# A change to a kernel

A Trainium2 kernel in raw Bass. Each change is traced through the code before it is run; then its result is given, and at the end why.

## The inputs

From the reference program:

~~~python
D_MODEL = 2048
BATCH = 1
SEQ = 256
DEPTH = 1
MIX_WIDTH = D_MODEL
POOL_WIDTH = MIX_WIDTH // 2
RWKV_WIDTH = MIX_WIDTH - POOL_WIDTH
POOL_WINDOWS = (2, 4, 8, 16)
N_POOL_GROUPS = len(POOL_WINDOWS)
POOL_GROUP = POOL_WIDTH // N_POOL_GROUPS
HEAD_SIZE = 64
N_RWKV_HEADS = RWKV_WIDTH // HEAD_SIZE
D_DECAY_LORA = 64
D_AAA_LORA = 64
D_MV_LORA = 32
D_GATE_LORA = 160
D_FF = 4 * D_MODEL
D_PLE = 256
NORM_EPS = 1e-6
GN_EPS = 64e-5
SHIFT_WIDTH = 3 * RWKV_WIDTH + D_DECAY_LORA + D_AAA_LORA + D_GATE_LORA
IN_WIDTH = POOL_WIDTH + SHIFT_WIDTH
GLA_HEADS = 4
GLA_DK = D_MODEL // 16
GLA_DV = D_MODEL // 8
GLA_GATE_RANK = 16
GLA_GATE_TAU = 16.0
GLA_CHUNK = 64
CONV_WIDTH = 4
NSA_HEADS = 8
NSA_KV_HEADS = 2
NSA_GROUP = NSA_HEADS // NSA_KV_HEADS
NSA_HEAD_DIM = 128
CMP_BLOCK = 32
CMP_STRIDE = 16
CMP_HIDDEN = 128
SEL_BLOCK = 64
SEL_TOPK = 16
WINDOW = 512
Q_BLOCK = 128
D_FF_2 = -(-8 * D_MODEL // (3 * 256)) * 256
EPS = 1e-6
NEG = -1e30
GLA_QK = GLA_HEADS * GLA_DK
def setup_inputs(seed=0):
    out = dict(first_inputs(seed))
    for name, value in second_inputs(seed + 1).items():
        if name != "x":
            out[name + "_2"] = value
    return out
def setup_inputs(seed=0):
    import zlib
    import numpy as np
    out = dict(_drawn_inputs(seed))
    spreads = {}
    factors = {'attn_norm': 3.089,
     'k_k': 6.054,
     'gn_g': 6.863,
     'gn_b': 6.575,
     'mlp_norm': 2.685,
     'ple_norm': 174.383,
     'attn_norm_g_2': 4.241,
     'gla_gate_w2_2': 3.24,
     'gla_gate_b_2': 64.0,
     'gla_norm_g_2': 6.719,
     'nsa_q_norm_g_2': 8.0,
     'nsa_kc_norm_g_2': 200.0,
     'nsa_ks_norm_g_2': 26.646,
     'nsa_kw_norm_g_2': 23.585,
     'cmp_k_pos_2': 8.0,
     'cmp_v_pos_2': 22.983,
     'ffn_norm_g_2': 12.669}
    for name, (base, spread) in spreads.items():
        noise = np.random.default_rng([zlib.crc32(name.encode()), seed]).standard_normal(out[name].shape)
        drawn = base * np.exp(spread * noise) if base else spread * noise
        out[name] = __import__('jax').numpy.asarray(drawn.astype(out[name].dtype))
    for name, factor in factors.items():
        out[name] = (out[name] * factor).astype(out[name].dtype)
    return out
~~~

## The kernel

This version passes the check below. Parts that the changes do not touch are left out, as marked.

~~~python
from contextlib import ExitStack
import numpy as np
import concourse.bass as bass
from concourse import mybir
F32 = mybir.dt.float32
ALU = mybir.AluOpType
ACT = mybir.ActivationFunctionType
AX = mybir.AxisListType.X
P = 128
T = 256
TT = T // P
D = 2048
KT = D // P
# ... lines 14 to 59 left out
    parts, at = constants(), 0
# ... lines 61 to 76 left out
SIGNALS = """
    w_used const_loaded zeroed rows_loaded norm_turned waup_loaded gup_loaded y_ready x_loaded sum_step
    out_stored w_low x_low rms_placed side_turned z_copied x1_low in_low head_sums wa_ready kk_squared head_acts
# ... lines 80 to 87 left out
    w_high x0_loaded x1_loaded n1_dve n1_act x1_high in_high wag_shifted lc_ready sd_ready gn_var gn_root
# ... lines 89 to 93 left out
def build(nc, inp, consts, out):
    ctx = ExitStack()
    places = {}
    def sbuf(name, shape, *r32_places):
        t = ctx.enter_context(nc.sbuf_tensor(name, shape, F32))
        at = nc.sbuf_base - 4 * int(np.prod(shape[1:]))
        places[name] = [(c, n, nc.alloc_sbuf_tensor_at(f"{name}_r{c}", [P, n], mybir.dt.float32r, offset=at + 4 * c))
                        for c, n in r32_places]
        return t
    def r32(ap, early=False):
        end = ap.offset + sum((n - 1) * step for step, n in list(ap.ap)[1:])
        known = places[ap.tensor.name]
        if ap.tensor.name == "arena":
            known = known[-EARLY:] if early else known[:-EARLY]
        for c, n, t in known:
            if c <= ap.offset and end < c + n:
                return bass.AP(tensor=t, offset=ap.offset - c, ap=[[n, P]] + [list(d) for d in ap.ap][1:])
    def high_of(ap, early=False):
        return r32(ap, early).bitcast(F32)
    xs = sbuf("xs", [P, TT, D])
    actT = sbuf("actT", [P, KT, T], (0, KT * T))
    ring = sbuf("ring", [P, 2, KT * CW], *((2048 * j, 2048) for j in range(8)))
# ... lines 116 to 125 stand in the diff
    R32_AT += [(SWL_AT, 56 * KT)]
    R32_AT += [(at // 8 * 8, n + 8) for at, n in ((Z_AT, 2048), (GA_AT, 2048))]
    EARLY = 2
    arena = sbuf("arena", [P, NA], *R32_AT)
    PS = ctx.enter_context(nc.psum_tensor("PS", [P, 8, 512], F32))
    S = {n: ctx.enter_context(nc.semaphore(n)) for n in SIGNALS.split()}
    def con(name):
        at, n = CONST_AT[name]
        return cst[:, at:at + n]
    def col(name, i=0):
        return pcol[:, COL[name] + i:COL[name] + i + 1]
    def split(v, dims):
        if len(dims) == 2:
            return v.rearrange("p (a b) -> p a b", a=dims[0])
        if len(dims) == 3:
            return v.rearrange("p (a b c) -> p a b c", a=dims[0], b=dims[1])
        if len(dims) == 4:
            return v.rearrange("p (a b c d) -> p a b c d", a=dims[0], b=dims[1], c=dims[2])
        return v
    def area(at, *dims):
        n = int(np.prod(dims))
        assert at + n <= NA, (at, dims)
        return split(arena[:, at:at + n], dims)
# ... lines 149 to 160 left out
    def unit_at(s, j):
        return ring[:, s, 2048 * j:2048 * (j + 1)]
    def half_at(s, q):
        return ring[:, s, 1024 * q:1024 * (q + 1)]
    def slot(s):
        return ring[:, s, :].rearrange("p (k n) -> p k n", k=KT)
    LO, HI = slice(0, C), slice(C, P)
    HALF = [LO, HI]
    ss, ms, sq, rs = (small[:, 2 * i:2 * i + 2] for i in range(4))
    gnm, gnv, gns = (small[:, 8 + 16 * i:24 + 16 * i] for i in range(3))
# ... lines 171 to 182 left out
    wag = area(AR_AT, KT, 288)
# ... lines 184 to 191 left out
    XH1, XL1 = ([unit_at(0, 2 * i + h).rearrange("p (k t) -> p k t", k=8) for h in range(2)] for i in range(2))
# ... lines 193 to 200 left out
    omu = small[:, 8:32]
# ... lines 202 to 208 left out
    bonus = zr
    Ytok = area(16 * ZW, TT, RW)
    waup = xflat[:, 0:RW]
    PW = T + 16
    ZP = xflat[:, RW:RW + HM * PW].rearrange("p (m t) -> p m t", m=HM)
    PB = [xflat[:, RW + HM * PW + i * PW:RW + HM * PW + (i + 1) * PW] for i in range(2)]
    SD = [area(SD_AT, HM, C), ring[:, 1, 0:HM * C].rearrange("p (m i) -> p m i", m=HM)]
    DIF = VM
    GT = area(B + 2048, HM, T)
    XN1 = area(B, TT, D)
    gain1 = small[:, 64:80]
    RB1 = area(AR_AT + 5632, T)
    chunk_sums = small[:, 56:64].rearrange("p (t c) -> p t c", t=TT)
    gain4 = small[:, 64:80]
    scaled_sums = small[:, 80:88].rearrange("p (t c) -> p t c", t=TT)
    rs_fin, rs_n4, rs_sq, rs_gate, rs_n5, scaled_ss = (small[:, 88 + 2 * i:90 + 2 * i] for i in range(6))
    SQ_AT = 26000
    square_out = area(SQ_AT, CW)
    diagonal = area(SQ_AT, TT, P)
    RB = con("levels")[:, 0:T]
    frow = area(25088, P)[0:16]
# ... lines 230 to 236 stand in the diff
    RQ = [area(8240 + 1024 * b, 4, T) for b in range(2)]
    pproj = area(8240, 4, 2, CW)
    ptok = area(AR_AT + 8192, TT, 256)
    pT = area(AR_AT + 8192, 2, T)
    fing = area(8240, 4, CW)
    TOK = {"n2": (HTH, HTL), "n3": (HTH, HTL), "n4": (XH, actT), "n5": (XH, HTL)}
    GC = 16 * (T + 3)
    ZG = area(0, 16, T + 3)
    LB = area(0, GH, T)
    WD = [area(1024 + 1024 * i, GH, T) for i in range(2)]
    Q1 = area(3072, GH, T)
    VTOK = area(0, TT, RW)
    KTOK = area(2048, TT, GH, GDK)
    GOQ = area(HTL_AT, 16, T)
    CV = area(GC + 4096, 16, T)
    OT = area(GC + 4096, TT, RW)
    XC = [area(10288 + 992 * i, CB, 31) for i in range(2)]
    actf = actT[:, :, :].rearrange("p k t -> p (k t)")
    gate_sb = split(actf[:, 3072:4096], (TT, CW))
    LRG, gates = area(16432, T), area(16688, TT, 24)
    LR = LRG[0:16]
    MX, SM, WT = (area(16736 + 48 * i, TT, 3, NH) for i in range(3))
    QSQ, KSQ = area(HTL_AT, 8, T), area(GC + 4096, 4, T)
# ... lines 260 to 263 left out
    SWH, SW = area(24064, KT, SWM), area(SWL_AT, KT, SWM)
# ... lines 265 to 269 left out
    GDEC = small[:, 8:8 + GH * NCH].rearrange("p (h c) -> p h c", h=GH)
# ... lines 271 to 280 left out
    PSW = [area(HIW_AT, 2, NH, P), area(XH_AT, 2, NH, T)]
# ... lines 282 to 285 left out
    HIO = [area(at, 1024) for at in (18944, 19968, HTL_AT, HTL_AT + 1024)]
# ... lines 287 to 291 left out
    def wcols(name, c0, n=CW, k0=0, nk=KT):
        return W[name].rearrange("(k p) n -> p k n", p=P)[:, k0:k0 + nk, c0:c0 + n]
    N_WAG, N_KRV, N_POOL, N_SMALL, N_OUT, N_F1, N_GATE = 0, 1, 7, 9, 10, 14, 46
    N_GLA, N_KCVC, N_KSVS, N_KWVW, N_GOQ, N_CMP, N_OUT2, N_REST2, N_F2, N_END = 50, 54, 55, 56, 57, 61, 62, 64, 66, 104
    F1_PARTS = 4
    F2_PARTS, F2_GROUPS = 3, 3
    F2_LAST = FF2 // CW - F2_PARTS * F2_GROUPS
    F2_N = 2 * F2_GROUPS + 4
    UNITS = {4: (0, 1, 2, 3), 3: (0, 1, 2), 2: (0, 2)}
    def used(n, i=None, per=2, unit=4):
        v = 4 * n + unit
        return v if i is None else i * (4 * per) + v
    def split_count(n, j, i=None, per=2):
# ... lines 305 to 307 left out
        return v if i is None else i * (4 * per) + v
# ... lines 309 to 311 left out
    def counts(units, j):
        q = units.index(j)
        return (units[q + 1] if q + 1 < len(units) else 4) - j
# ... lines 315 to 322 left out
    def _(sp):
        def load(n, dsts, srcs, i=None, per=2):
            for h in range(2):
                if n >= 2:
                    whole = n - 2 in (N_POOL, N_POOL + 1, N_SMALL)
                    sp.wait_ge(S["w_used"], used(n - 2, i, per, 4 if whole else 2 * (h + 1)))
                sp.dma_start(dsts[h], srcs[h]).then_inc(S[f"w_loaded{2 * (n % 2) + h}"], 16)
        def k_halves(n, name, c0, nc=CW, k0=0, nk=KT // 2, i=None, per=2, step=0, k_step=0):
# ... lines 331 to 340 left out
            load(n, dsts, srcs, i, per)
        def column_halves(n, name, c0, i=None, per=2, step=0):
            w = W[name].rearrange("(k p) n -> p k n", p=P)
            dsts, srcs = [], []
            for h in range(2):
                at = c0 + h * CW // 2
                dsts.append(ring[:, n % 2, 4096 * h:4096 * (h + 1)].rearrange("p (k n) -> p k n", k=KT))
                srcs.append(w[:, :, slice(at, at + CW // 2) if i is None else slice(i * step + at, i * step + at + CW // 2)])
            load(n, dsts, srcs, i, per)
# ... lines 350 to 360 left out
        for t, rows in enumerate(ROWS):
            at = 0
            for name, n in rows:
# ... lines 364 to 366 left out
                elif name == "mu_tail":
                    dst, src = prow[at:at + 1, t, 0:32], W["mu_shift"][26 * P:].unsqueeze(0)
                elif name == "r_k":
                    src = W["r_k"].rearrange("(r e) c -> r (e c)", e=2)
                elif name == "gla_conv_w_2":
# ... lines 372 to 376 left out
        def unit_load(n, j):
            if n > N_KRV:
                sp.wait_ge(S["w_used"], used(n - 1, unit=j + 1))
# ... lines 380 to 385 left out
            sp.dma_start(unit_at(1, j).rearrange("p (k n) -> p k n", k=8 if n < N_POOL else KT), src)\
# ... lines 387 to 389 left out
        sp.wait_ge(S["norm_turned"], KT // 2)
# ... lines 391 to 396 left out
        sp.wait_ge(S["w_used"], used(N_POOL + 1, unit=2))
        sp.dma_start(gup, W["g_up"][0:P]).then_inc(S["gup_loaded"], 16)
        sp.dma_start(gup2, W["g_up"][P:]).then_inc(S["gup_loaded"], 16)
        sp.wait_ge(S["w_used"], used(N_POOL + 1, unit=3))
# ... lines 401 to 403 left out
        sp.wait_ge(S["w_used"], used(N_SMALL))
        sp.dma_start(xs[:], xin).then_inc(S["x_loaded"], 16)
        for n in range(N_OUT + 1, N_F1):
            k_halves(n, "w_out", CW * (n - N_OUT))
        for i in range(F1_PARTS):
            for c in range(4):
                column_halves(N_F1 + c, "w_ffn_up", CW * c, i, 8, 4 * CW)
            for g in range(4):
                k_halves(N_F1 + 4 + g, "w_ffn_down", CW * g, i=i, per=8, k_step=KT)
        load_loop(N_GATE, 4, "w_ple_gate", 0)
        for i in range(2):
            for j in range(2):
                column_halves(N_GLA + j, "w_in_2", j * CW, i, step=2 * CW)
# ... lines 417 to 422 left out
        for n in range(N_OUT2, N_F2):
# ... lines 424 to 426 left out
        def ffn2_part(n, c0, groups, i=None):
            for m in range(groups):
                for j, name in enumerate(("w_gate_2", "w_up_2")):
                    column_halves(n + 2 * m + j, name, c0 + m * CW, i, F2_N, F2_GROUPS * CW)
            for g in range(4):
                k_halves(n + 2 * groups + g, "w_down_2", CW * g, k0=c0 // P, nk=(8, 4) if groups == 3 else 4,
                         i=i, per=F2_N, k_step=4 * F2_GROUPS)
        for i in range(F2_PARTS):
            ffn2_part(N_F2, 0, F2_GROUPS, i)
        ffn2_part(N_F2 + F2_PARTS * F2_N, F2_PARTS * F2_GROUPS * CW, F2_LAST)
# ... lines 437 to 441 left out
    def _(pe):
        def loaded(n, i=None):
            v = 16 * (n // 2 + 4)
            for h in range(2):
                pe.wait_ge(S[f"w_loaded{2 * (n % 2) + h}"], v if i is None else i * 16 + v)
        def rows_out(n, dst, m, k_tiles=KT, f0=0):
            for k in range(k_tiles):
                mm = pe.matmul(dst, slot(n % 2)[:, k, f0:f0 + m], actT[:, k, :], start=(k == 0), stop=(k == k_tiles - 1))
            return mm
        def chunk_rows(n, g, tiles=4):
            for f in range(tiles):
                mm = rows_out(n, half(g)[:, f, :], P, f0=f * P)
            return mm
        def three(dst, weights, tokens, first, last, early=False):
            (wh, wl), (xh, xl) = weights, tokens
            for q, (w, x) in enumerate(((wh, xh), (wh, xl), (wl, xh))):
                mm = pe.matmul(dst, r32(w, early), r32(x, early), start=first and q == 0, stop=last and q == 2)
            return mm
        def split_rows(n, g, tokens, i=None, per=2, fresh=None):
            xh, xl = tokens
            for j in range(4):
                pe.wait_ge(S["w_low"], split_count(n, j, i, per))
# ... lines 464 to 470 stand in the diff
                            pe.wait_ge(S["x_low"], XSPLIT[fresh] + 5 + k // 2)
                        c = slice(f * P, (f + 1) * P)
                        mm = three(pair[g][:, f, h * T:(h + 1) * T], (wh[:, k, c], wl[:, k, c]),
                                   (xh[:, k0 + k, :], xl[:, k0 + k, :]), k0 + k == 0, k0 + k == KT - 1)
                    if f:
                        mm.then_inc(S["w_used"], 1)
                    if fresh and j == 0 and f == (fresh == "n4"):
                        turn(fresh, 3)
        def turn(p, c):
            pe.wait_ge(S["sum_step"], CLOSES[p] + c + 1)
            banks = 2 if p == "n4" else 4
            for j in (2 * c, 2 * c + 1):
                if j >= banks:
                    pe.wait_ge(S["x_low"], XSPLIT[p] + j - banks + 1)
                for q in range(2):
                    for t in range(TT):
                        k = 2 * j + q
                        mm = pe.transpose(PS[:, 8 - banks + j % banks, q * T + t * P:q * T + (t + 1) * P],
                                          xs[:, t, k * P:(k + 1) * P], ident)
                mm.then_inc(S["norm_turned"], 1)
        def split_tokens(n, out, xh, xl, i=None, per=2, units=UNITS[4], ready=None, after=None):
            for q, j in enumerate(units):
# ... lines 493 to 499 stand in the diff
                        mm = three(out[:, t, :], (xh(x)[:, tok], xl(x)[:, tok]), (wh[:, k, :], wl[:, k, :]),
                                   x == 0, x == 4 * len(units) - 1)
                mm.then_inc(S["w_used"], counts(units, j))
                if after and q in after:
                    after[q]()
        def first_tokens():
            pe.wait_ge(S["const_loaded"], 32)
            pe.transpose(PS[:, 7, 0:16], arow, ident[0:16, 0:16]).then_inc(S["side_turned"], 1)
            for j in range(KT // 2):
                pe.wait_ge(S["x0_loaded" if j < 4 else "x1_loaded"], 16)
                if j == 7:
                    pe.wait_ge(S["n1_dve"], 1)
                for q in range(2):
                    for t in range(TT):
                        k = 2 * j + q
                        mm = pe.transpose(PS[:, j, q * T + t * P:q * T + (t + 1) * P], xs[:, t, k * P:(k + 1) * P], ident)
                mm.then_inc(S["norm_turned"], 1)
        def factors_over_rows(n):
            pe.wait_ge(S["rms_placed"], TT * (n + 1))
            for t in range(TT):
                mm = pe.matmul(PS[:, 4, t * P:(t + 1) * P], con("ones"), diagonal[:, t, :], start=True, stop=True)
# ... lines 521 to 523 left out
        def narrow(f, n):
            for k in range(KT):
# ... lines 526 to 530 left out
                mm = pe.matmul(half(0)[0:n, f, :], wag[:, k, f * P:f * P + n], actT[:, k, :], start=(k == 0), stop=(k == KT - 1))
# ... lines 532 to 540 left out
        def split_kr(n):
            pe.wait_ge(S["z_copied"], n)
            for j in range(4):
# ... lines 544 to 548 left out
                wh, wl = (a.rearrange("p (k n) -> p k n", k=8) for a in (high_at(u), unit_at(1, j)))
                for f in range(2):
                    for k in range(8):
                        c = slice(f * P, (f + 1) * P)
                        mm = three(pair[n % 2][:, f, h * T:(h + 1) * T], (wh[:, k, c], wl[:, k, c]),
                                   (XH1[j % 2][:, k, :], XL1[j % 2][:, k, :]), k0 + k == 0, k0 + k == KT - 1, True)
# ... lines 555 to 598 left out
        def pool_tile(q, half):
            u = 24 + q
            if half == 0:
# ... lines 602 to 604 left out
                elif q != 5:
                    pe.wait_ge(S["z_copied"], 7 + q if q < 5 else 8 + q)
            wh, wl = (a.rearrange("p (k n) -> p k n", k=KT) for a in (high_at(u), unit_at(1, q % 4)))
            for k in range(8 * half, 8 * half + 8):
                mm = three(PS[:, pool_bank(q), 0:T], (wh[:, k, :], wl[:, k, :]),
                           (XH1[half][:, k - 8 * half, :], XL1[half][:, k - 8 * half, :]), k == 0, k == KT - 1, True)
# ... lines 611 to 748 left out
        for i in range(F1_PARTS):
            if i == F1_PARTS - 1:
# ... lines 751 to 755 left out
            for c in range(4):
# ... lines 757 to 760 left out
                split_rows(N_F1 + c, c % 2, TOK["n2"], i, 8, fresh="n2" if i == c == 0 else None)
            for g in range(4):
# ... lines 763 to 766 left out
                if i == F1_PARTS - 1 and g == 1:
                    pe.wait_ge(S["side_copied"], 1)
                    pe.wait_ge(S["rs_ready"], 1)
                split_tokens(N_F1 + 4 + g, pair[g % 2], lambda k: XH[:, k, :], lambda k: actT[:, k, :], i, 8,
                             ready=(lambda q: pe.wait_ge(S["ffn1_low"], i * 4 + (q + 1))) if g == 0 else None,
                             after={0: lambda: turn("n3", g - 1)} if i == F1_PARTS - 1 and g else None)
# ... lines 773 to 782 left out
        for c in range(4):
            pe.wait_ge(S["sum_step"], SUM["gate"] + c - 1)
            split_tokens(N_GATE + c, pair[c % 2], lambda k: gh[:, k, :], lambda k: gl[:, k, :],
# ... lines 786 to 788 left out
        for c in range(4):
# ... lines 790 to 792 left out
            split_rows(N_GLA + c, c % 2, TOK["n4"], fresh="n4" if c == 0 else None)
            if c == 0:
                factors_over_rows(1)
        def half_unit(n, q):
            g, j, e = n % 2, q // 2, q % 2
            pe.wait_ge(S["w_low"], half_count(n, q))
            h, k0 = j // 2, j % 2 * 8 + 4 * e
            wh, wl = (a.rearrange("p (k n) -> p k n", k=4) for a in (HIH[q % 4], half_at(n % 2, q)))
            for f in range(2):
                c = slice(f * P, (f + 1) * P)
                for k in range(4):
                    dst, x = pair[g][:, f, h * T:(h + 1) * T], (XH[:, k0 + k, :], actT[:, k0 + k, :])
                    first, last = k0 + k == 0, k0 + k == KT - 1
                    if n in (N_KSVS, N_KWVW) and h == 1:
                        mm = three(dst, (x[0][:, c], x[1][:, c]), (wh[:, k, :], wl[:, k, :]), first, last)
                    else:
                        mm = three(dst, (wh[:, k, c], wl[:, k, c]), x, first, last)
            mm.then_inc(S["w_used" if e else "half_used"], 1)
        for n in range(N_KCVC, N_GOQ):
# ... lines 812 to 814 left out
            if n == N_KSVS:
                pe.wait_ge(S["w_low"], NARROW)
                for k in range(KT):
                    mm = three(PS[0:SWM, 4, 0:T], (SWH[:, k, :], SW[:, k, :]), (XH[:, k, :], actT[:, k, :]),
                               k == 0, k == KT - 1)
# ... lines 820 to 844 left out
        def gate_query(c, *units, between=None):
            n = N_GOQ + c
            for j in units:
# ... lines 848 to 964 left out
        def first_half(*qs):
            for q in qs:
# ... lines 967 to 969 left out
                pe.wait_ge(S["w_low"], half_count(n, q % 8))
# ... lines 971 to 974 left out
                wh, wl = (a.rearrange("p (k n) -> p k n", k=2) for a in (HIO[q % 4], half_at(n % 2, q % 8)))
                for k in range(2):
                    for t in range(TT):
                        x, tok = 2 * (q % 4) + k, slice(t * P, (t + 1) * P)
                        mm = three(first_sums[c][:, t, :], (XH2[:, x, tok], actT[:, x, tok]), (wh[:, k, :], wl[:, k, :]),
# ... lines 980 to 1020 left out
            for q, (s, kt) in enumerate(parts):
                g = g0 + q
                pe.wait_ge(S["pt_copied"], g + 1)
                if s == 2:
                    mm = pe.matmul(o, VCMP[:, kv, :], PTC[g % 4], start=False, stop=True)
                else:
                    mm = pe.matmul(o, VSW[:, s, kt, kv * DH:(kv + 1) * DH], PTR[g % 4], start=(q == 0), stop=False)
                mm.then_inc(S["pt_used"], 1)
                if q + 4 < len(parts):
                    turned(q + 4)
        pe.wait_ge(S["cs_read"], 2)
        pe.wait_ge(S["sum_step"], SUM["first2"] + 2)
        attention(0, 0, 8)
        attention(0, 1, 9)
        first_half(10, 11)
        attention(1, 0, 12)
        attention(1, 1, 13)
        first_half(14, 15)
        pe.wait_ge(S["att_out"], TT * KVH)
        for c in range(4):
            n = N_REST2 + c // 2
            if c >= 2:
# ... lines 1043 to 1049 stand in the diff
                        mm = three(pair[c % 2][:, t, :], (XH2[:, x, tok], actT[:, x, tok]), (wh[:, k, :], wl[:, k, :]),
                                   x == 8, x == KT - 1)
                mm.then_inc(S["w_used"], 1)
                if j % 2 == 0 and c:
                    turn("n5", c - 1)
        def ffn2_part(n, groups, silus, sums, i=None, per=F2_N):
            def at(v, step):
                return v if i is None else i * step + v
            units = UNITS[groups]
            for m in range(groups):
                if m == 0:
                    pe.wait_ge(S["sum_step"], at(sums - 1, 4))
                else:
                    pe.wait_ge(S["ffn2_scaled"], at(silus + m, F2_GROUPS))
                split_rows(n + 2 * m, 0, TOK["n5"], i, per, fresh="n5" if i == m == 0 else None)
                if i == m == 0:
                    factors_over_rows(2)
                if m == 0:
                    pe.wait_ge(S["sum_step"], at(sums, 4))
                else:
                    pe.wait_ge(S["ffn2_mul"], at(silus + m, F2_GROUPS))
                split_rows(n + 2 * m + 1, 1, TOK["n5"], i, per)
            for g in range(4):
# ... lines 1073 to 1076 left out
                split_tokens(n + 2 * groups + g, pair[g % 2], lambda k: HTH[:, k, :], lambda k: actT[:, k, :], i, per, units,
                             (lambda q: pe.wait_ge(S["ffn2_low"], at(silus + q + 1, F2_GROUPS))) if g == 0 else None)
        for i in range(F2_PARTS):
            ffn2_part(N_F2, F2_GROUPS, 0, SUM["ffn2"], i)
        ffn2_part(N_F2 + F2_PARTS * F2_N, F2_LAST, F2_PARTS * F2_GROUPS, SUM["ffn2"] + 4 * F2_PARTS)
    @block.scalar
    def _(act):
# ... lines 1084 to 1088 left out
        def copy(dst, src, scale=1.0):
            return act.activation(dst, src, ACT.Copy, scale=scale)
# ... lines 1091 to 1099 left out
        def scaled_squares(c):
            act.wait_ge(S["chunk_scaled"], c + 1)
            for t in range(TT):
                act.wait_ge(S["chunk_summed"], SUMMED["scaled"] - 8 + 2 * c + t)
                act.activation(square_out, xs[:, t, CW * c:CW * (c + 1)], ACT.Square,
                               accum_out=scaled_sums[:, t, c:c + 1]).then_inc(S["chunk_summed"], 1)
        def tokens_high(p, gain, c):
            banks = 2 if p == "n4" else 4
            for j in (2 * c, 2 * c + 1):
                act.wait_ge(S["norm_turned"], KT // 2 * NORMS[p] + j + 1)
                for q in range(2):
                    k = 2 * j + q
                    by = gain4[:, k:k + 1] if p == "n4" else col(gain, k)
                    ins = copy(r32(TOK[p][0][:, k, :]), PS[:, 8 - banks + j % banks, q * T:(q + 1) * T], by)
                ins.then_inc(S["x_high"], 1)
        def norm_chunk(p, gain, c):
            squares(p, c)
            tokens_high(p, gain, c)
        def high(n, js, i=None, per=2, units=UNITS[4], free=False):
            for j in js:
                if j % 2 == 0:
# ... lines 1121 to 1128 stand in the diff
        for j in range(1, KT // 2, 2):
            act.wait_ge(S["norm_turned"], j + 1)
            for q in range(2):
                k = 2 * j + q
                ins = copy(actT[:, k, :], PS[:, j, q * T:(q + 1) * T], gain1[:, k:k + 1])
            ins.then_inc(S["n1_act"], 1)
        act.activation(XN1[:, 0, :], xs[:, 0, :], ACT.Square, accum_out=ss[:, 0:1]).then_inc(S["chunk_summed"], 1)
        root("n1")
        for h in range(2):
            act.wait_ge(S["n1_dve"], 6 + h)
            copy(r32(XH1[h]), XN1[:, h, :].rearrange("p (k t) -> p k t", k=8)).then_inc(S["x1_high"], 1)
        def high1(n, *js):
            for j in js:
                u = 4 * (n - N_KRV) + j
                act.wait_ge(S[f"w_loaded{j}"], 16 * n)
                if high_free(u):
                    act.wait_ge(S["w_used"], high_free(u))
                copy(r32(high_at(u), True), unit_at(1, j)).then_inc(S["in_high"], 1)
        high1(1, 0, 1)
        act.wait_ge(S["side_turned"], 2)
        copy(pcol[:], PS[:, 5, 0:2 * P]).then_inc(S["z_copied"], 1)
        act.wait_ge(S["wag_shifted"], 1)
# ... lines 1151 to 1157 left out
        def z_out(n):
            act.wait_ge(S["w_used"], used(n))
            at = (8, 12, 0, 4, 16, 20)[n - N_KRV]
            for i in range(4):
                z, mu = pair[n % 2][:, i % 2, i // 2 * T:(i // 2 + 1) * T], col("mu_shift", at + i)
                copy(Z[:, at + i, 1:ZW], z, omu[:, at + i:at + i + 1])
                ins = copy((VM if at < 16 else tmp1)[:, (at + i) % 8, :], z, mu)
# ... lines 1165 to 1176 left out
        for m in range(HM):
            copy(kk[:, m, :], zk[:, m, :], col("k_k", m))
# ... lines 1179 to 1202 left out
        copy(kk.rearrange("p m t -> p (m t)"), banks4).then_inc(S["head_acts"], 1)
        high1(6, 3)
        high1(7, 0)
        for g in range(2 * (NCH - 1)):
            c, m0 = g // 2, g % 2 * 4
            act.wait_ge(S["bk_turned"], g + 1)
            copy(BKtok(c)[:, m0:m0 + 4, :], PS[:, 4 + g % 4, :].rearrange("p (m j) -> p m j", m=4)).then_inc(S["bk_copied"], 1)
        def pool_in(q):
            act.wait_ge(S["w_used"], used(N_POOL + q // 4, unit=q % 4 + 1))
            copy(ZP[:, q, 16:PW], PS[:, pool_bank(q), 0:T]).then_inc(S["z_copied"], 1)
# ... lines 1213 to 1217 left out
        for g in range(4):
            act.wait_ge(S["d_turned"], g + 1)
            copy(Di[:, 2 * g:2 * g + 2].rearrange("p m c j -> p (m c j)"), PS[:, INV[g], :]).then_inc(S["d_ready"], 1)
        def place_v(c):
            act.wait_ge(S["v_turned"], c + 1)
            for e in range(2):
                h = HALF[1 - e]
                ins = copy(UV(c)[h, :, e, :], PS[h, 4 + c, :].rearrange("p (m i) -> p m i", m=HM))
# ... lines 1226 to 1231 left out
        for e in range(2):
            copy(G[HALF[e], :, e, :, 0:C], AR[HALF[e], :, :, 0:C]).then_inc(S["at_placed"], 1)
# ... lines 1234 to 1240 left out
        def mixer_high(q):
            copy(r32(XH[:, 4 * q:4 * q + 4, :]), actT[:, 4 * q:4 * q + 4, :]).then_inc(S["mixed_high"], 1)
        def pool_scaled(h):
            act.wait_ge(S["w_used"], used(N_SMALL, unit=1 + 3 * h))
            for m in range(4 * h, 4 * h + 4):
                copy(actT[:, m, :], PS[:, m // 2, m % 2 * T:(m % 2 + 1) * T], col("pool_scale", m)).then_inc(S["pool_out"], 1)
            act.wait_ge(S["pool_out"], 4 * h + 4)
            mixer_high(h)
        def gate_out(h):
            act.wait_ge(S["w_used"], used(N_SMALL, unit=2 + h))
            copy(GT[:, 4 * h:4 * h + 4, :].rearrange("p m t -> p (m t)"), banks4[:, 1024 * h:1024 * (h + 1)])\
                .then_inc(S["gate_copied"], 1)
        for c in range(NCH):
            act.wait_ge(S["u_ready"], c + 1)
            copy(UV(c)[LO, :, 0, :], PS[LO, 1, :].rearrange("p (m i) -> p m i", m=HM)).then_inc(S["u_placed0"], 1)
            if c < 3:
                pool_in(5 + c)
            if c < NCH - 1:
                act.wait_ge(S["sd_ready"], c + 1)
                copy(UV(c + 1)[LO, :, 0, :], SD[(c + 1) % 2][LO]).then_inc(S["s_placed0"], 1)
# ... lines 1261 to 1264 left out
            elif c == 2:
                group_root(0)
            if c % 2:
                t = c // 2
                act.wait_ge(S["y_ready"], c + 1)
                copy(Ytok[:, t, :].rearrange("p (m e i) -> p e m i", m=HM, e=2),
# ... lines 1271 to 1287 left out
        for i in range(F1_PARTS):
            for c in range(8):
                n = N_F1 + c
# ... lines 1291 to 1294 left out
                if i == F1_PARTS - 1:
                    if c == 0:
                        act.wait_ge(S["side_turned"], 3)
                        copy(pT.rearrange("p k t -> p (k t)"), PS[:, 4, :]).then_inc(S["side_copied"], 1)
# ... lines 1299 to 1301 left out
                if c < 4:
                    act.wait_ge(S["w_used"], used(n, i, 8))
                    act.activation(by_half(RQ[c % 2]), out_rows(c % 2), ACT.Relu).then_inc(S["ffn1_relu"], 1)
        for c in range(4):
            n = N_GATE + c
# ... lines 1307 to 1313 left out
            act.wait_ge(S["w_used"], used(n))
# ... lines 1315 to 1319 left out
        def high_half(n, *qs):
            for q in qs:
                if q % 4 == 0:
                    act.wait_ge(S[f"w_loaded{2 * (n % 2) + q // 4}"], 16 * (n // 2 + 4))
                if n == N_KCVC and q < 4:
                    act.wait_ge(S["w_used"], used(n - 1, unit=q // 2 + 1))
                elif q % 2:
# ... lines 1327 to 1329 left out
                copy(r32(HIH[q % 4]), half_at(n % 2, q)).then_inc(S["w_high"], 1)
        for c in range(4):
            n = N_GLA + c
# ... lines 1333 to 1343 left out
        def values_out(n):
            act.wait_ge(S["groups_read"], 10 + n - N_KSVS)
            for t in range(TT):
                ins = copy(VSW[:, n - N_KSVS, t], pair[n % 2][:, t, T:2 * T], rs_n4[:, t:t + 1])
# ... lines 1348 to 1356 left out
        act.wait_ge(S["w_used"], used(N_GLA + 3))
        copy(r32(SWH), SW).then_inc(S["w_high"], 1)
# ... lines 1359 to 1399 left out
        def v_copy(t):
            act.wait_ge(S["gv_turned"], t + 1)
            copy(VTOK[:, t, :], PS[:, 4 + 2 * t:6 + 2 * t, :].rearrange("p b n -> p (b n)")).then_inc(S["gkv_copied"], 1)
        def o_copy(t):
            act.wait_ge(S["go_ready"], 2 * t + 2)
            copy(OT[:, t, :], PS[:, 4:6, :].rearrange("p b n -> p (b n)")).then_inc(S["o_copied"], 1)
        act.wait_ge(S["gk_turned"], 1)
        copy(KTOK.rearrange("p t h d -> p (t h d)"), PS[:, 6:8, :].rearrange("p b n -> p (b n)")).then_inc(S["gkv_copied"], 1)
# ... lines 1408 to 1412 left out
        for i in range(2):
            copy(XC[i][:, :, 30:31], PS[:, 2, i * CB:(i + 1) * CB].unsqueeze(2)).then_inc(S["side_copied"], 1)
        act.wait_ge(S["nk_ready"], 2)
        o_copy(0)
        def o_root(t):
            act.wait_ge(S["gn_var"], TT + t + 1)
            act.activation(small[:, 32:36], small[:, 28:32], ACT.Sqrt).then_inc(S["gn_root"], 1)
        def high_first(*qs):
            for q in qs:
# ... lines 1422 to 1424 left out
                if q < 2:
                    act.wait_ge(S["w_used"], used(N_GOQ + 3))
                elif q < 4:
                    act.wait_ge(S["on_read"], 4)
                elif q % 2:
# ... lines 1430 to 1432 left out
                copy(r32(HIO[q % 4]), half_at(n % 2, q % 8)).then_inc(S["w_high"], 1)
# ... lines 1434 to 1440 left out
        def attention_high(t, kv):
            k = 8 + kv * GRP
            copy(r32(XH2[:, k:k + GRP, t * P:(t + 1) * P]), PS[:, kv, :].rearrange("p (h t) -> p h t", h=GRP))\
# ... lines 1444 to 1450 left out
        for i in range(4):
            act.wait_ge(S["on_read"], i + 1)
            copy(r32(XH2[:, 2 * i:2 * i + 2, :]), actT[:, 2 * i:2 * i + 2, :]).then_inc(S["gla_high"], 1)
        act.wait_ge(S["w_used"], used(N_CMP))
        for i in range(2):
            link(copy(HB[i][:, 0:1], PS[:, 3, i * 31 + 30:i * 31 + 31]))
# ... lines 1457 to 1462 left out
        copy(VCMP.rearrange("p v d -> p (v d)"), PS[0:NB, 3, P:P + KVH * DH]).then_inc(S["side_copied"], 1)
# ... lines 1464 to 1480 left out
        for kv in range(KVH):
            for s, kt in [(s, kt) for s in range(2) for kt in range(TT)] + [(2, 0)]:
                act.wait_ge(S["pt_ready"], g + 1)
                act.wait_ge(S["pt_used"], g - 3)
                if s == 2:
                    ins = copy(PTC[g % 4], PS[0:NB, PT_BANKS[g % 4], :])
                else:
                    ins = copy(PTR[g % 4], PS[:, PT_BANKS[g % 4], :])
# ... lines 1489 to 1495 left out
        act.wait_ge(S["w_used"], used(N_OUT2 + 1, unit=3))
        high(N_REST2, (1, 2, 3), free=True)
        for c in range(4):
# ... lines 1499 to 1502 left out
            elif c == 2:
                high(N_F2, (0, 1))
        high(N_F2, (2,))
        def ffn2_part(n0, groups, i=None, last=False):
            plan = [UNITS[4]] * (2 * groups) + [UNITS[groups]] * 4 + [UNITS[4]]
            for c, (units, after) in enumerate(zip(plan, plan[1:])):
                n = n0 + c
                high(n, units[-1:], i, F2_N, units)
# ... lines 1511 to 1513 left out
                if not (last and c == len(plan) - 2):
                    high(n + 1, after[:-1], i, F2_N, after)
# ... lines 1516 to 1518 left out
        for i in range(F2_PARTS):
            ffn2_part(N_F2, F2_GROUPS, i)
        ffn2_part(N_F2 + F2_PARTS * F2_N, F2_LAST, last=True)
    @block.vector
    def _(v):
# ... lines 1524 to 1537 left out
            for t in range(TT):
                v.tensor_scalar(diagonal[:, t, :], ident, factors[:, t:t + 1], None, ALU.mult).then_inc(S["rms_placed"], 1)
        def copy_rows(n, rows=RB):
            v.wait_ge(S["rb_turned"], n)
            link(v.tensor_copy(rows, PS[:, 4, 0:T]))
        def times_rows(dst, src, rows=RB):
            by = rows[0:dst.shape[0]]
            for n in reversed(dst.shape[1:-1]):
                by = by.unsqueeze(1).broadcast_to([by.shape[0], n] + list(by.shape[1:]))
            return v.tensor_tensor(dst, src, by, ALU.mult)
        def tokens_low(p, gain, c):
            banks = 2 if p == "n4" else 4
            th, tl = TOK[p]
            for j in (2 * c, 2 * c + 1):
                v.wait_ge(S["x_high"], XSPLIT[p] + j + 1)
                for q in range(2):
                    k = 2 * j + q
                    by = gain4[:, k:k + 1] if p == "n4" else col(gain, k)
                    ins = v.scalar_tensor_tensor(r32(tl[:, k, :]), PS[:, 8 - banks + j % banks, q * T:(q + 1) * T], by,
                                                 high_of(th[:, k, :]), ALU.mult, ALU.subtract)
                ins.then_inc(S["x_low"], 1)
        def low(n, js, i=None, per=2, units=UNITS[4]):
# ... lines 1560 to 1566 stand in the diff
                ins = v.tensor_tensor(xs[:, :, at], pair[g], xs[:, :, at], ALU.add)
            else:
                for t in range(TT):
                    ins = v.scalar_tensor_tensor(xs[:, t, at], pair[g][:, t], by[:, t:t + 1], xs[:, t, at], ALU.mult, ALU.add)
            ins.then_inc(S["sum_step"], 1)
        def columns(c):
            return slice(CW * c, CW * (c + 1))
        v.wait_ge(S["side_turned"], 1)
        v.tensor_copy(gain1, PS[:, 7, 0:16]).then_inc(S["n1_dve"], 1)
        v.wait_ge(S["n1_dve"], 1)
        for j in range(0, KT // 2, 2):
            v.wait_ge(S["norm_turned"], j + 1)
            for q in range(2):
                k = 2 * j + q
                ins = v.tensor_scalar(actT[:, k, :], PS[:, j, q * T:(q + 1) * T], gain1[:, k:k + 1], None, ALU.mult)
            ins.then_inc(S["n1_dve"], 1)
        link(v.tensor_tensor_reduce(out=XN1[:, 1, :], in0=xs[:, 1, :], in1=xs[:, 1, :], scale=1.0, scalar=0.0,
                                    op0=ALU.mult, op1=ALU.add, accum_out=ss[:, 1:2]))
        v.wait_ge(S["chunk_summed"], SUMMED["n1"])
        link(root("n1", v.tensor_scalar(ms, ss, 1.0 / D, EPS, ALU.mult, ALU.add), rs))
        place_diagonal(rs)
        copy_rows(1, RB1)
# ... lines 1589 to 1592 left out
        def low1(n, *js):
            for j in js:
                u = 4 * (n - N_KRV) + j
                v.wait_ge(S["in_high"], u + 1)
                w = unit_at(1, j)
                v.tensor_tensor(r32(w), w, high_of(high_at(u), True), ALU.subtract).then_inc(S["in_low"], 1)
        for h in range(2):
            v.wait_ge(S["x1_high"], h + 1)
            v.tensor_tensor(r32(XL1[h]), XN1[:, h, :].rearrange("p (k t) -> p k t", k=8), high_of(XH1[h]), ALU.subtract)\
# ... lines 1602 to 1605 left out
        v.wait_ge(S["w_used"], used(N_WAG))
# ... lines 1607 to 1611 left out
        v.tensor_tensor(DIF[:, 0:2, :], Z[:, 24:26, 0:T], Z[:, 24:26, 1:ZW], ALU.subtract)
        link(v.tensor_tensor(DIF[0:32, 2, :], Z[0:32, 26, 0:T], Z[0:32, 26, 1:ZW], ALU.subtract))
# ... lines 1614 to 1654 left out
        for m in range(HM):
            ins = v.tensor_scalar(tmp1[:, m, :], ga[:, m, :], 1.0, col("k_a", m), ALU.subtract, ALU.mult)
# ... lines 1657 to 1706 left out
        for lv in range(len(LEVELS)):
# ... lines 1708 to 1719 left out
            elif lv in (1, 3):
# ... lines 1721 to 1725 left out
        def group_squares(t):
# ... lines 1727 to 1730 left out
            link(v.tensor_tensor(y, y, along(gnm, C), ALU.subtract))
# ... lines 1732 to 1740 left out
        for c in range(NCH):
# ... lines 1742 to 1747 left out
            elif c == 2:
# ... lines 1749 to 1763 left out
        def mixer_low(q):
            v.wait_ge(S["mixed_high"], q + 1)
            x = actT[:, 4 * q:4 * q + 4, :]
            v.tensor_tensor(r32(x), x, high_of(XH[:, 4 * q:4 * q + 4, :]), ALU.subtract).then_inc(S["sum_step"], 1)
# ... lines 1768 to 1784 left out
        for c in range(4):
# ... lines 1786 to 1789 left out
            add_out(used(N_OUT + c), c % 2, columns(c))
        for i in range(F1_PARTS):
            for c in range(8):
                n = N_F1 + c
# ... lines 1794 to 1798 left out
                if i == F1_PARTS - 1:
                    if c == 4:
                        v.wait_ge(S["side_turned"], 3)
                        g4 = COL["attn_norm_g_2"]
                        v.tensor_tensor(gain4, PS[:, 5, 0:16], pcol[:, g4:g4 + KT], ALU.mult).then_inc(S["rs_ready"], 1)
                    if c > 4:
                        tokens_low("n3", "ple_norm", c - 5)
                if 1 <= c <= 4:
                    v.wait_ge(S["ffn1_high"], i * 4 + c)
                    tiles = slice(4 * (c - 1), 4 * c)
                    v.tensor_tensor(r32(actT[:, tiles]), RQ[(c - 1) % 2], high_of(XH[:, tiles]), ALU.subtract).then_inc(S["ffn1_low"], 1)
                low(n + 1, (0, 1, 2), i, 8)
                if c >= 4:
                    add_out(used(n, i, 8), c % 2, columns(c - 4), rs_sq)
        def scale_residual(c):
            v.wait_ge(S["fing_loaded"], 16)
            v.wait_ge(S["norm_turned"], KT // 2 * NORMS["n4"] + 2 * c + 2)
# ... lines 1816 to 1818 left out
        for c in range(4):
            n, r = N_GATE + c, xs[:, :, columns(c)]
# ... lines 1821 to 1831 left out
        def low_half(n, *qs):
            for q in qs:
                v.wait_ge(S["w_high"], half_count(n, q))
                u = half_at(n % 2, q)
                v.tensor_tensor(r32(u), u, high_of(HIH[q % 4]), ALU.subtract).then_inc(S["w_low"], 1)
# ... lines 1837 to 1847 left out
        def group_out(c):
            n = N_GLA + c
            v.wait_ge(S["w_used"], used(n))
# ... lines 1851 to 1853 left out
        for c in range(4):
            n = N_GLA + c
# ... lines 1856 to 1872 left out
            elif c < 3:
# ... lines 1874 to 1880 left out
        def keys_out(n):
            v.wait_ge(S["w_used"], used(n))
# ... lines 1883 to 1890 left out
        def level_diffs(*levels):
            for n in levels:
# ... lines 1893 to 1895 left out
                v.tensor_tensor(halves(WD[n % 2], w, 0), ref, first, ALU.subtract)
                v.tensor_tensor(halves(WD[n % 2], w, 1), halves(LB, w, 1), ref, ALU.subtract).then_inc(S["level_diff"], 1)
# ... lines 1898 to 1915 left out
        def gate_query(c):
            v.wait_ge(S["w_used"], used(N_GOQ + c))
# ... lines 1918 to 1934 left out
        v.wait_ge(S["w_high"], NARROW)
        v.tensor_tensor(r32(SW), SW, high_of(SWH), ALU.subtract).then_inc(S["w_low"], 1)
# ... lines 1937 to 1953 left out
        link(v.scalar_tensor_tensor(LB, LB, 0.0, Q1, ALU.min, ALU.subtract))
# ... lines 1955 to 1958 left out
        v.tensor_tensor(K4.rearrange("p h (c j) -> p (h c) j", c=NCH), along(lbf[:, :, C - 1], C), lbf, ALU.subtract)\
# ... lines 1960 to 2019 left out
        om, ov, osq = small[:, 24:28], small[:, 28:32], small[:, 32:36]
        oj = area(XH_AT + 2048, GH, GDV)
        def low_first(*qs):
            for q in qs:
                n = N_OUT2 + q // 8
                v.wait_ge(S["w_high"], half_count(n, q % 8))
                u = half_at(n % 2, q % 8)
                v.tensor_tensor(r32(u), u, high_of(HIO[q % 4]), ALU.subtract).then_inc(S["w_low"], 1)
# ... lines 2028 to 2080 left out
        def attention_low(t, kv):
            v.wait_ge(S["att_high"], t * KVH + kv + 1)
            k = 8 + kv * GRP
            v.tensor_tensor(r32(actT[:, k:k + GRP, t * P:(t + 1) * P]), PS[:, kv, :].rearrange("p (h t) -> p h t", h=GRP),
                            high_of(XH2[:, k:k + GRP, t * P:(t + 1) * P]), ALU.subtract).then_inc(S["att_out"], 1)
# ... lines 2086 to 2096 left out
        def mixed_low(i):
            v.wait_ge(S["gla_high"], i + 1)
            x = slice(2 * i, 2 * i + 2)
            v.tensor_tensor(r32(actT[:, x, :]), actT[:, x, :], high_of(XH2[:, x, :]), ALU.subtract).then_inc(S["gla_low"], 1)
# ... lines 2101 to 2159 left out
        for c in range(4):
# ... lines 2161 to 2164 left out
            elif c == 2:
                low(N_F2, (0, 1))
            add_out(4 * N_REST2 + 2 * c + 2, c % 2, columns(c))
        low(N_F2, (2,))
        def ffn2_part(n0, groups, muls, i=None, last=False):
# ... lines 2170 to 2172 left out
            for c, (units, after) in enumerate(zip(plan, plan[1:])):
                n = n0 + c
                low(n, units[-1:], i, F2_N, units)
# ... lines 2176 to 2179 left out
                if c % 2 == 0 and 2 <= c <= 2 * groups:
# ... lines 2181 to 2183 left out
                    v.tensor_tensor(r32(actT[:, tiles]), RQ[1], high_of(HTH[:, tiles]), ALU.subtract).then_inc(S["ffn2_low"], 1)
                if not (last and c == len(plan) - 2):
                    low(n + 1, after[:-1], i, F2_N, after)
                if c < 2 * groups and c % 2 == 0:
                    if i == c == 0:
                        copy_rows(3)
                    v.wait_ge(S["w_used"], used(n, i, F2_N))
                    times_rows(by_half(RQ[0]), out_rows(0)).then_inc(S["ffn2_scaled"], 1)
                elif c < 2 * groups:
                    v.wait_ge(S["w_used"], used(n, i, F2_N))
                    v.wait_ge(S["ffn2_silu"], at(muls + c // 2 + 1))
                    v.tensor_tensor(by_half(RQ[1]), out_rows(1), by_half(RQ[0]), ALU.mult).then_inc(S["ffn2_mul"], 1)
                elif c >= 2 * groups:
                    g = c - 2 * groups
                    add_out(used(n, i, F2_N), g % 2, columns(g), rs_n5)
        for i in range(F2_PARTS):
            ffn2_part(N_F2, F2_GROUPS, 0, i)
        ffn2_part(N_F2 + F2_PARTS * F2_N, F2_LAST, F2_PARTS * F2_GROUPS, last=True)
    @block.gpsimd
    def _(pool):
# ... lines 2204 to 2211 left out
        pool.wait_ge(S["w_used"], used(N_KRV + 3))
# ... lines 2213 to 2223 left out
        for m in range(HM):
# ... lines 2225 to 2233 left out
            link(pool.tensor_tensor(ZP[:, m, 16:PW], src[:, 16:PW], ZP[:, m, 16:PW], ALU.subtract))
# ... lines 2235 to 2238 left out
        for i in range(F1_PARTS):
            for c in range(4):
                pool.wait_ge(S["ffn1_relu"], i * 4 + (c + 1))
                r = RQ[c % 2]
                pool.tensor_tensor(r32(XH[:, 4 * c:4 * c + 4]), r, r, ALU.mult)
                pool.tensor_tensor(r, r, r, ALU.mult).then_inc(S["ffn1_high"], 1)
        pool.wait_ge(S["ffn1_low"], 4 * F1_PARTS)
# ... lines 2246 to 2253 left out
        pool.wait_ge(S["w_used"], used(N_GLA - 1))
# ... lines 2255 to 2278 left out
        for i in range(F2_PARTS):
            for m in range(F2_GROUPS):
                pool.wait_ge(S["ffn2_mul"], i * F2_GROUPS + (m + 1))
                pool.tensor_tensor(r32(HTH[:, 4 * m:4 * m + 4]), RQ[1], one, ALU.mult).then_inc(S["ffn2_high"], 1)
        for m in range(F2_LAST):
            pool.wait_ge(S["ffn2_mul"], F2_PARTS * F2_GROUPS + m + 1)
            pool.tensor_tensor(r32(HTH[:, 4 * m:4 * m + 4]), RQ[1], one, ALU.mult).then_inc(S["ffn2_high"], 1)
# ... lines 2286 to 2307 left out
~~~

## The check

Each version is built for the chip and then run in the instruction-level simulator with its race detector on. The run must end, and the outputs must be finite and agree with the reference within bounds. A version can fail by a data race, a semaphore race, a deadlock, NaN or inf, wrong values, a read of memory that it has not written, or a refusal by the build. The simulator fills memory that was never written with NaN and refuses most reads of bytes that still belong to an earlier tile. The race detector takes semaphore waits and drains, with what follows from them, as order. Queue order serves between TensorE's matmuls and transposes, except in the row-tile case below; on another engine it does not order a compute instruction's write after an earlier compute instruction's read, whatever the distance. It also counts as data races, when nothing orders them, two engines on one PSUM bank and 32-partition quadrant, reads included; two matmuls from different row tiles of one tiling mode into one bank and quadrant; and two Pool instructions in which different Q7 cores both read or both write the same 16 partitions, the cores being counted from each operand's start partition. A wait on an engine's compute instruction covers its earlier compute instructions. Most reads of SBUF or PSUM bytes last written under another tensor's name are refused, padding included.

## Change 1, to the kernel above

~~~diff
--- before.py
+++ after.py
@@ -116,10 +116,11 @@
     GLAMASK_AT = CONST_AT["glamask"][0]
     cst = sbuf("cst", [P, GLAMASK_AT])
     pcol = sbuf("pcol", [P, 2 * P])
-    small = sbuf("small", [P, 104])
+    small = sbuf("small", [P, 132])
     NA = 26560
     HIW_AT, XH_AT, HTH_AT, HTL_AT = 16896, 12336, 0, 4144
-    R32_AT = [(HIW_AT + 2048 * j, 2048) for j in range(4)] + [(at, KT * T) for at in (XH_AT, HTH_AT, HTL_AT)]
+    WIDE_AT = 16448
+    R32_AT = [(HIW_AT + 2048 * j, 2048) for j in range(4)] + [(WIDE_AT + 2112 * j, 2112) for j in range(4)] + [(at, KT * T) for at in (XH_AT, HTH_AT, HTL_AT)]
     Z_AT = 16 * (T + 1)
     GA_AT, A_AT = 27 * (T + 1) + 3 * 2048, 27 * (T + 1) + 5 * 2048
     SWL_AT = 25088
@@ -230,7 +231,16 @@
     arow = frow
     gup, gup2 = ring[:, 1, 2048:3072], ring[0:32, 1, 3072:4096]
     poolw = ring[:, 1, 4096:6144].rearrange("p (q n) -> p q n", q=8)
-    HIW = [area(HIW_AT + 2048 * j, 2048) for j in range(4)]
+    def high_home(n, i, j):
+        if n < 0:
+            part = (i or 0) + (n - N_F1) // 8
+        elif n >= N_F2:
+            part = (i or 0) + (n - N_F2) // F2_N
+        elif n<0:
+            part = 0
+        else:
+            return area(HIW_AT + 2048 * j, 2048)
+        return area(WIDE_AT + 2112 * j + 16 * part, 2048)
     HIH = [area(HIW_AT + 1024 * j, 1024) for j in range(4)]
     XH = area(XH_AT, KT, T)
     HTH, HTL = area(HTH_AT, KT, T), area(HTL_AT, KT, T)
@@ -464,7 +474,7 @@
                 h, k0 = j // 2, j % 2 * 8
                 if fresh and j < 2:
                     pe.wait_ge(S["x_low"], XSPLIT[fresh] + 4 + 2 * j)
-                wh, wl = (a.rearrange("p (k n) -> p k n", k=8) for a in (HIW[j], unit_at(n % 2, j)))
+                wh, wl = (a.rearrange("p (k n) -> p k n", k=8) for a in (high_home(n, i, j), unit_at(n % 2, j)))
                 for f in range(2):
                     for k in range(8):
                         if fresh and j == 1 and f == 0 and k in (4, 6):
@@ -493,7 +503,7 @@
                 pe.wait_ge(S["w_low"], split_count(n, j, i, per))
                 if ready is not None:
                     ready(q)
-                wh, wl = (a.rearrange("p (k n) -> p k n", k=4) for a in (HIW[j], unit_at(n % 2, j)))
+                wh, wl = (a.rearrange("p (k n) -> p k n", k=4) for a in (high_home(n, i, j), unit_at(n % 2, j)))
                 for k in range(4):
                     for t in range(TT):
                         x, tok = 4 * q + k, slice(t * P, (t + 1) * P)
@@ -1043,7 +1053,7 @@
                 pe.wait_ge(S["sum_step"], SUM["out2"] + c - 1)
             for j in (2 * (c % 2), 2 * (c % 2) + 1):
                 pe.wait_ge(S["w_low"], split_count(n, j))
-                wh, wl = (a.rearrange("p (k n) -> p k n", k=4) for a in (HIW[j], unit_at(n % 2, j)))
+                wh, wl = (a.rearrange("p (k n) -> p k n", k=4) for a in (high_home(n, i, j), unit_at(n % 2, j)))
                 for k in range(4):
                     for t in range(TT):
                         x, tok = 8 + j % 2 * 4 + k, slice(t * P, (t + 1) * P)
@@ -1121,8 +1131,8 @@
                     v = 16 * (n // 2 + 4)
                     act.wait_ge(S[f"w_loaded{2 * (n % 2) + j // 2}"], v if i is None else i * (8 * per) + v)
                 if not free:
-                    act.wait_ge(S["w_used"], used(n - 1, i, per, j + 1))
-                copy(r32(HIW[j]), unit_at(n % 2, j)).then_inc(S["w_high"], counts(units, j))
+                    act.wait_ge(S["w_used"], used(n - 1, i, per, min(j + 2, 4) if n == N_GLA else j + 1))
+                copy(r32(high_home(n, i, j)), unit_at(n % 2, j)).then_inc(S["w_high"], counts(units, j))
         act.dma_start(cst[:, 0:2 * P], consts[:, 0:2 * P]).then_inc(S["const_loaded"], 16)
         act.dma_start(arow, W["attn_norm"].rearrange("(r c) -> r c", c=P)).then_inc(S["const_loaded"], 16)
         act.wait_ge(S["n1_dve"], 1)
@@ -1560,7 +1570,7 @@
             for j in js:
                 v.wait_ge(S["w_high"], split_count(n, j, i, per) + (counts(units, j) - 1))
                 u = unit_at(n % 2, j)
-                v.tensor_tensor(r32(u), u, high_of(HIW[j]), ALU.subtract).then_inc(S["w_low"], counts(units, j))
+                v.tensor_tensor(r32(u), u, high_of(high_home(n, i, j)), ALU.subtract).then_inc(S["w_low"], counts(units, j))
         def add_out(w, g, at, by=None):
             v.wait_ge(S["w_used"], w)
             if by is None:
~~~

### Trace

1. The diff, hunk by hunk.
- `small` grows from 104 to 132 columns; no printed line uses the new ones.
- `WIDE_AT = 16448`; `R32_AT` gains four float32r aliases of `arena`, 2112 columns each, at 16448, 18560, 20672, 22784.
- `HIW` becomes `high_home(n, i, j)`: `HIW_AT + 2048*j` for 0 ≤ n < 66, else `WIDE_AT + 2112*j + 16*part`.
- `split_rows`, `split_tokens` and the `N_REST2` loop on TensorE read it.
- `high` on ScalarE writes it; its `w_used` wait rises for `n == N_GLA`.
- `low` on VectorE reads it.

2. The branches. Both `n < 0` branches are dead, since chunk numbers are non-negative. Chunks below `N_F2 = 66` keep their old address. `N_END = 104`, `F2_N = 10`, so parts i = 0, 1, 2 use n = 66..75 and the last part starts at 96 with i None: 66 + 30 + 2·2 + 4 = 104 gives `F2_LAST = 2`. Part is i + (n − 66)//10. The lookahead `high(n + 1, after[:-1], i, ...)` at n = 75 gives n + 1 = 76, part i + 1. The next part then uses n = 66 with i + 1: part i + 1. For i = 2, n = 76 gives 3, and n = 96..103 with i None gives 3. All three engines agree on the address.

3. The `N_REST2` loop passes whatever `i` the TensorE function last bound. With n = 64 or 65 the `else` branch returns without using it. A loop over `i` runs earlier in that function, so the name is bound.

4. New ranges, as columns [start, end):
- part 0: j0 16448–18496, j1 18560–20608, j2 20672–22720, j3 22784–24832.
- part 3: j0 16496–18544, j1 18608–20656, j2 20720–22768, j3 22832–24880.
Each lies inside its own 2112-column alias, and 24880 < `NA`. The old ranges were j0 16896–18944, j1 18944–20992, j2 20992–23040, j3 23040–25088.

5. Which alias does `r32` pick? It takes the first entry with `c <= ap.offset and end < c + n`, and the old aliases come first. New j0 starts below 16896; new j1 starts in old j0 and ends past 18944; new j2 starts in old j1 and ends past 20992; new j3 starts in old j2 and ends past 23040. None fits an old alias, so each resolves to its wide alias. The new entries are in the middle of the list, so `known[-EARLY:]` is unchanged. An older access resolves differently only if it fitted no old HIW alias but fits a wide one: `XH` (12336–16432), `SWH` (24064–24960, past 24896), `HIH` and `HIO` do not change. ScalarE writes, and VectorE (`high_of`) and TensorE read, under the same alias name, and each copy writes all 2048 columns before they are read.

6. Does the move to part 0 overwrite something live? The old chunk before n = 66 is n = 65 (`N_REST2 + 1`), read by TensorE at the old addresses. ScalarE's `high(N_F2, (0, 1))` waits on `used(n - 1, i, per, j + 1)`.
- j = 0 writes 16448–18496 and waits for `w_used` ≥ 4·65 + 1 = 261: TensorE has finished unit 0 of chunk 65. The overlap is with old j0 only.
- j = 1 writes 18560–20608, waits for 262; it overlaps old j0 and old j1, both finished.
- j = 2 writes 20672–22720, waits for 263; it overlaps old j1 and old j2.
- j = 3 writes 22784–24832, waits for 264; it overlaps old j2 and old j3.
The shift is downward, so each new unit touches only old units ≤ j. The loop increments `w_used` once per j, in order. VectorE's read of those old units precedes TensorE's use through `w_low`, so the same waits cover it.

7. The newly covered columns 16448–16896 lie below `HIW_AT`. They hold `LRG` (16432–16688), `gates` (16688–16736) and `MX, SM, WT` (16736–16880). These belong to the attention phase. TensorE waits `pe.wait_ge(S["att_out"], TT * KVH)` before the `N_REST2` loop, and `att_out` is raised by VectorE's `attention_low`; a wait on an engine's compute instruction covers its earlier compute instructions. The write at j = 0 follows `w_used` ≥ 261, which follows that wait. VectorE's uses before the last `attention_low` are therefore ordered. The lines that read `MX`, `SM`, `WT` and `gates` are left out. ScalarE's own reads feed the attention result and so precede `att_out` by data flow. The addresses of `XH2`, `PB`-like side buffers at lines 260–291 are also left out; `XH_AT + KT*T` = 16432 ends 16 columns below `WIDE_AT`.

8. During the second FFN, the other printed live buffers are `HTH` (0–4096), `HTL` (4144–8240), `XH` (to 16432), `RQ` (8240–10288), `diagonal` and `square_out` (26000 up). None meets 16448–24880.

9. Part changes. Unit j of part p + 1 starts 16 columns above unit j of part p. It ends at most at 2112·j + 2096, inside its own 2112 slot, so it overlaps only the previous unit j. The wait `used(n - 1, i, per, j + 1)` covers that, as for any chunk. For the three-unit down chunks, `UNITS[3] = (0, 1, 2)`, unit 2 raises `w_used` by 2; for `UNITS[2] = (0, 2)` each raises by 2. Unit 3 of an earlier chunk is finished before any later chunk's count is reached. The first 16 columns left stale by the shift are not read.

10. The raised wait at `n == N_GLA`: j = 0, 1, 2, 3 wait for units 2, 3, 4, 4 of chunk 49, values 198, 199, 200, 200. Can this close a cycle? TensorE's units of chunk 49 need `w_low` for chunk 49, which needs ScalarE's `high(49, 3)`. In the printed pattern `high(n, last)` is issued before `high(n + 1, first three)`: ScalarE writes unit 3 of chunk 49, then units 0–2 of chunk 50. Unit 2 now needs 200, all of chunk 49. VectorE's `low(49, 3)` precedes `low(50, ...)` in the same pattern, so TensorE reaches 200 without chunk 50. The `w_high` count for unit 3 of chunk 49 precedes those of chunk 50 in `split_count` order, so the issue order cannot be otherwise. The remaining risk is a `ready` or `after` hook of chunk 49 (lines 786–788) that needs a ScalarE instruction queued after `high(50, ...)`; those lines and 1307–1313 are left out. The printed `act.wait_ge(S["w_used"], used(n))` in the gate loop already waits for 200 at c = 3. The wait only strengthens order, so it adds no race.

11. Space. `small` grows by 28 × 4 = 112 bytes a partition; the aliases take no new space. Printed sizes: `xs` 16384, `actT` 16384, `ring` 65536, `arena` 106240, `pcol` 1024, `small` 528, sum 206096 bytes. The Trainium skill, page "SBUF — State Buffer", gives about 208 KiB usable, which leaves about 6,700 bytes for `cst`, whose size `GLAMASK_AT` is left out. The total cannot be formed. The growth also moves `arena`, and the alias offsets follow `at`.

12. Weighing. No printed line gives a fault. The riskiest new access is the write of 16448–18496 by `high(N_F2, (0, 1))` over old unit 0 and the attention scratch; `act.wait_ge(S["w_used"], used(n - 1, i, per, j + 1))` with value 261, behind the `att_out` wait, closes it. Open points rest on unseen lines: the size of `cst` and the hooks of chunk 49. The forecast is a pass.

Verdict before the run: it passes the check (chance of passing: 72 in 100).

### Result

The version read memory that it had not written, or went out of bounds.

~~~text
RuntimeError: Attempt to read data for sbuf tensor arena_r16896_58 (id: 22) accessed memory that's potentially conflicting with
  - arena_r16448_62 (line 100, 
~~~

## Trying a fix

The message, cut after "(line 100,", refuses a read through `arena_r16896` of bytes that `arena_r16448` holds. Step 5 resolves whole 2048-column units, as ScalarE and VectorE do; TensorE's `three` calls `r32` on slices. In part 0, `wh[:, 2, c]` of unit 0 starts at 16448 + 512 = 16960 and ends at 17087. That fits the old entry 16896–18944, which stands first in `R32_AT`, so the matmul reads under the old name what `copy(r32(high_home(n, i, j)), ...)` wrote under the wide one. The added `R32_AT` entries overlapping the old ones set this off. Units 1 to 3 and the moving operands in `split_tokens` slip likewise. A repair must leave the old entries out for chunks from `N_F2`; reordering the list would merely misname older slices.

~~~diff
--- before.py
+++ after.py
@@ -101,9 +101,9 @@
                         for c, n in r32_places]
         return t
-    def r32(ap, early=False):
+    def r32(ap, early=False, wide=False):
         end = ap.offset + sum((n - 1) * step for step, n in list(ap.ap)[1:])
         known = places[ap.tensor.name]
         if ap.tensor.name == "arena":
-            known = known[-EARLY:] if early else known[:-EARLY]
+            known = known[-EARLY:] if early else known[4 if wide else 0:-EARLY]
         for c, n, t in known:
             if c <= ap.offset and end < c + n:
@@ -463,8 +463,8 @@
                 mm = rows_out(n, half(g)[:, f, :], P, f0=f * P)
             return mm
-        def three(dst, weights, tokens, first, last, early=False):
+        def three(dst, weights, tokens, first, last, early=False, wide=False):
             (wh, wl), (xh, xl) = weights, tokens
             for q, (w, x) in enumerate(((wh, xh), (wh, xl), (wl, xh))):
-                mm = pe.matmul(dst, r32(w, early), r32(x, early), start=first and q == 0, stop=last and q == 2)
+                mm = pe.matmul(dst, r32(w, early, wide), r32(x, early, wide), start=first and q == 0, stop=last and q == 2)
             return mm
         def split_rows(n, g, tokens, i=None, per=2, fresh=None):
@@ -482,5 +482,5 @@
                         c = slice(f * P, (f + 1) * P)
                         mm = three(pair[g][:, f, h * T:(h + 1) * T], (wh[:, k, c], wl[:, k, c]),
-                                   (xh[:, k0 + k, :], xl[:, k0 + k, :]), k0 + k == 0, k0 + k == KT - 1)
+                                   (xh[:, k0 + k, :], xl[:, k0 + k, :]), k0 + k == 0, k0 + k == KT - 1, wide=n >= N_F2)
                     if f:
                         mm.then_inc(S["w_used"], 1)
@@ -509,5 +509,5 @@
                         x, tok = 4 * q + k, slice(t * P, (t + 1) * P)
                         mm = three(out[:, t, :], (xh(x)[:, tok], xl(x)[:, tok]), (wh[:, k, :], wl[:, k, :]),
-                                   x == 0, x == 4 * len(units) - 1)
+                                   x == 0, x == 4 * len(units) - 1, wide=n >= N_F2)
                 mm.then_inc(S["w_used"], counts(units, j))
                 if after and q in after:
~~~

With `wide`, the first four entries are skipped, so every slice lies in its own wide alias, the one under which ScalarE wrote it. `XH`, `HTH` and `HTL` stand later in the list and still resolve; `ring` and `actT` keep their own lists. Chunks below `N_F2` keep the old lookup. No count or space changes. The remaining risk is a second fault at 16448–16896, where left-out attention lines may still use scratch; the waits make that unlikely. Chance of passing: 86 in 100.

The patched version passed the check.

The run confirms that `wide` gives writer and readers one name; the patched version was not run on a chip. Addresses, waits and emitted order stay as change 1 made them, so only the check is quieted: the program does the same work. Nothing of the change is given up. Leaving the old entries out is one repair and not, as "must" said before the run, the only one: choosing the alias from the whole unit and slicing afterwards would also give one name. No run tested the `three` hunk's argument for each operand alone, and the literal 4 depends on the list's order.

## Why change 1 failed

The deciding rule is the check's: most reads of SBUF or PSUM bytes last written under another tensor's name are refused, this matmul's among them. Before the change each `HIW[j]` coincided with one alias, so a unit and all its slices shared a name. On the chip a slice has the same address under either name, since an alias stands at `offset=at + 4 * c` and `r32` subtracts the same `c` from `ap.offset`, and `w_high`, then `w_low`, order the reads after the write.

The trace in hindsight. Step 5 went wrong: "None fits an old alias, so each resolves to its wide alias", then "ScalarE writes, and VectorE (`high_of`) and TensorE read, under the same alias name". The first statement holds for the whole unit, which is what ScalarE and VectorE pass; the second is false for TensorE. The step assumed that TensorE hands `r32` the same range, although the printed `three` calls it on `wh[:, k, c]` or `wh[:, k, :]`. The slice `wh[:, 2, c]` of unit 0, worked by hand, would have shown it; `wh[:, 0, c]` of that unit would not, since it starts below 16896.

Step 12's "No printed line gives a fault" is false. The ranges of step 4 and the wait values of step 6 hold, and the patched version rests on them unchanged.

To carry over. When a change adds aliases that overlap existing ones and a first-fit lookup such as `r32` picks the name, resolve the lookup for the range passed at every call site, slices included. Check that each reader gets the name under which the writer wrote those bytes.
